# A change to a kernel

A Trainium2 kernel in raw Bass for eight cores. Each change is traced through the code before it is run; then its result is given, and at the end why.

## The inputs

From the reference program:

~~~python
D_MODEL = 1024
BATCH = 8
SEQ = 2048
DEPTH = 1
DEC_BATCH = 128
DEC_SEQ = 1
PAST_LEN = 16384
PAGE_SIZE = 128
N_META = 16
POOL_WIDTH = D_MODEL // 2
POOL_WINDOWS = (2, 4, 8, 16)
POOL_GROUPS = len(POOL_WINDOWS)
POOL_GROUP = POOL_WIDTH // POOL_GROUPS
POOL_MAXW = max(POOL_WINDOWS)
POOL_BUF = POOL_MAXW - 1
HG_HEADS = 4
HG_WIDTH = D_MODEL // 2
HG_DK = 128
HG_DV = HG_WIDTH // HG_HEADS
HG_KTOT = HG_HEADS * HG_DK
HG_CHUNK = 64
D_FF = 4 * D_MODEL
EPS = 1e-6
SPLITS = (POOL_WIDTH, HG_KTOT, HG_KTOT, HG_WIDTH, HG_WIDTH, D_MODEL, D_MODEL)
N_IN = sum(SPLITS)
kernel_name = 'hybrid_pool_hgrn2_meta_decoder_step'
def setup_inputs(seed: int = 0) -> dict:
    key = jax.random.key(seed)
    ks = jax.random.split(key, 20)
    nrm = jax.random.normal
    f32 = jnp.float32
    return {
        'x_prompt': nrm(ks[0], (BATCH, SEQ, D_MODEL), f32),
        'x_sample': nrm(ks[1], (DEC_BATCH, DEC_SEQ, D_MODEL), f32),
        'state_pool': nrm(ks[2], (DEPTH, DEC_BATCH, POOL_BUF, POOL_WIDTH), f32) * 0.5,
        'state_hgrn': nrm(ks[3], (DEPTH, DEC_BATCH, HG_HEADS, HG_DK, HG_DV), f32) * 0.5,
        'meta_tokens': nrm(ks[4], (N_META, D_MODEL), f32),
        'g_mix': 1.0 + 0.02 * nrm(ks[5], (DEPTH, D_MODEL), f32),
        'w_in': nrm(ks[6], (DEPTH, D_MODEL, N_IN), f32) * D_MODEL ** -0.5,
        'w_pool': nrm(ks[7], (DEPTH, POOL_GROUPS, POOL_GROUP, POOL_GROUP), f32) * POOL_GROUP ** -0.5,
        'pool_scale': 1.0 + 0.02 * nrm(ks[8], (DEPTH, POOL_WIDTH), f32),
        'hgrn_lb_logits': 0.5 * nrm(ks[9], (DEPTH + 1, HG_KTOT), f32),
        'g_onorm': 1.0 + 0.02 * nrm(ks[10], (DEPTH, HG_DV), f32),
        'w_a': nrm(ks[11], (DEPTH, POOL_WIDTH, D_MODEL), f32) * POOL_WIDTH ** -0.5,
        'w_b': nrm(ks[12], (DEPTH, HG_WIDTH, D_MODEL), f32) * HG_WIDTH ** -0.5,
        'w_out': nrm(ks[13], (DEPTH, D_MODEL, D_MODEL), f32) * D_MODEL ** -0.5,
        'g_mlp': 1.0 + 0.02 * nrm(ks[14], (DEPTH, D_MODEL), f32),
        'w_up': nrm(ks[15], (DEPTH, D_MODEL, D_FF), f32) * D_MODEL ** -0.5,
        'w_down': nrm(ks[16], (DEPTH, D_FF, D_MODEL), f32) * D_FF ** -0.5,
        'g_final': 1.0 + 0.02 * nrm(ks[17], (D_MODEL,), f32),
    }
~~~

## The kernel

This version passes the check below. Parts that the changes do not touch are left out, as marked.

~~~python
from contextlib import ExitStack
import numpy as np
import concourse.bass as bass
import concourse.mybir as mybir
from concourse.bass_utils import run_bass_kernel_spmd
F32 = mybir.dt.float32
BF16 = mybir.dt.bfloat16
U32 = mybir.dt.uint32
AF = mybir.ActivationFunctionType
ALU = mybir.AluOpType
AXX = mybir.AxisListType.X
EPS = 1e-6
# ... lines 13 to 20 left out
SEMAPHORES = (
    "f_mm", "v_mm", "u_mm", "q_mm", "og_mm", "ga_mm", "ya_mm", "gb_mm", "yb_mm", "o_mm", "x_tr",
    "kt_tr", "A_mm", "U_mm", "O_mm", "ob_tr", "pool_mm", "row_tr", "fold_mm", "so_mm", "sos_tr",
    "up_mm", "down_mm", "ups_mm", "ups_tr",
    "lbs", "exs", "x_sq", "xn", "sf_", "ln_", "ex_", "uext", "q32", "sog", "sga", "sgb", "ktT", "osq", "obT", "h2c",
    "row", "scast", "sosT", "rt", "foldA", "d_yA", "d_sq1", "d_sq2",
    "const", "xn0", "hT", "hB", "scan", "dlt", "kt", "qt", "v_", "sgate", "pstep", "pooled", "hist", "plc", "us_", "plS", "Ev", "AT", "Tst",
# ... lines 28 to 34 stand in the diff
    t = np.arange(128)[None, :]
    psel = np.zeros((128, 4, 8), np.float32)
# ... lines 37 to 42 left out
class Banks:
# ... lines 44 to 51 left out
    def one(self, unit, sem, value):
        b = self.at % self.n
        self.at += 1
        was, self.freed[b] = self.freed[b], (sem, value)
        self.home[unit] = b
        return b, [was] if was else []
# ... lines 58 to 66 left out
def build_program():
    nc = bass.Bass("TRN2", target_bir_lowering=False, dynamic_dma_scratch_size=4096)
    def din(name, shape):
        return nc.dram_tensor(name, shape, F32, kind="ExternalInput").ap()
    def dout(name, shape):
        return nc.dram_tensor(name, shape, F32, kind="ExternalOutput").ap()
# ... lines 73 to 89 left out
    nhp = dout("nhp", [4, 128, 128])
    nps = dout("nps", [16, 15, 512])
# ... lines 92 to 97 stand in the diff
        ps = es.enter_context(nc.psum_tensor("ps", [128, 8, 512], F32))
        S = {n: es.enter_context(nc.semaphore(n)) for n in SEMAPHORES}
# ... lines 100 to 108 left out
        Swdn = [(Sw["gb1"], 32), (S["wa_in"], 32), (S["wb_in"], 32), (Swdn[0], 16), (Swdn[1], 16), (S["wo_in"], 32)]
        Sxs = es.enter_context(nc.semaphore("xs_in"))
        def view(off, n, dt):
            a = arena[:, off // 2:(off + n * (4 if dt == F32 else 2)) // 2]
            return a.bitcast(F32) if dt == F32 else a
# ... lines 114 to 123 left out
        wb = view(take(8192), 4096, BF16).rearrange("p (c n) -> p c n", c=4)
# ... lines 125 to 146 left out
        st = keep(64, F32)
# ... lines 148 to 182 left out
        sog = view(o_sog, 2048, BF16).rearrange("p (t n) -> p t n", t=4)
        o_pt = take(4224)
# ... lines 185 to 191 stand in the diff
        T2 = [view(o_T2 + 2176 * i, 544, F32) for i in range(2)]
        sgb = T2
        o_T3 = take(4 * 2176)
        T3 = [view(o_T3 + 2176 * i, 544, F32) for i in range(4)]
        t2 = T3[0:2]
        osq = [T3[2 + i][:, 0:512] for i in range(2)]
        sga = [keep(544, BF16) for i in range(2)]
# ... lines 199 to 204 stand in the diff
        q32 = T1
        s0 = [view(o_T1 + 2176 * i, 512, F32).rearrange("p (h n) -> p h n", h=4) for i in range(4)]
# ... lines 207 to 239 left out
        def lane(j):
            return slice(32 * j, 32 * j + 32)
        banks = Banks()
# ... lines 243 to 250 left out
        def ci(g, m):
            return 4 * g + m + 1
        def gi(g, m):
            return 8 * g + m + 1
# ... lines 255 to 264 left out
        def bti(k):
            return k + 1
        def hbi(g, t):
            return 4 * g + t + 1
        def hT_of(g):
            return 1 if g == 3 else 0
# ... lines 271 to 276 stand in the diff
            return 544 if g == 0 else 512
        def d0(g):
# ... lines 279 to 287 left out
        def _(h):
            def xt(g, t):
# ... lines 290 to 293 left out
                src = xnsp if t < 0 else xn[t % 2]
# ... lines 295 to 301 left out
                for k in range(8):
                    i = h.transpose(out=o[:, k, 0:rows], in_=src[0:rows, k * 128:(k + 1) * 128], identity=ident_b[0:rows, 0:rows])
                i.then_inc(S["x_tr"], 1)
            def xt_next(g, t):
                b, free = banks.one(("xt", g, t), S["hT"], xi(g, t))
                for f in free:
# ... lines 308 to 313 left out
            def feature(unit, W, m, g, done, sem, value):
                H = hT[g % 2]
                if g == 0:
                    b, free = banks.two(unit, sem, value)
                else:
                    b, free = banks.one(unit, sem, value)
                for f in free:
# ... lines 321 to 329 left out
            def f_unit(g, m):
                if m == 0:
                    h.wait_ge(S["hT"], xi(g, 3))
                feature(("f", g, m), wf[m // 2], m % 2, g, S["f_mm"], S["sf_"], ci(g, m))
            def f_first():
                h.wait_ge(Sw["f"], 16)
                h.wait_ge(S["hT"], 3)
                for half in range(2):
                    for m in range(4):
                        if half == 0 and m == 1:
                            xt(0, 2)
                        if half == 0 and m == 2:
                            h.wait_ge(S["f2_in"], 16)
# ... lines 343 to 351 left out
            def u_unit(g, m):
                if g == 0 and m == 0:
                    h.wait_ge(Sw["u"], 16)
                feature(("u", g, m), wblk[SLOT["u"]], m, g, S["u_mm"], S["uext"], ci(g, m))
            def q_unit(g, m):
                if g == 0 and m == 0:
                    h.wait_ge(Sw["q"], 16)
                feature(("q", g, m), wblk[SLOT["q"]], m, g, S["q_mm"], S["q32"], ci(g, m))
            def ga_unit(g, m):
                if g == 0 and m % 4 == 0:
                    h.wait_ge(Sw[f"ga{m // 4}"], 16)
                feature(("ga", g, m), wblk[SLOT[f"ga{m // 4}"]], m % 4, g, S["ga_mm"], S["sga"], gi(g, m))
            def gb_unit(g, m):
                if g == 0 and m % 4 == 0:
                    h.wait_ge(Sw[f"gb{m // 4}"], 16)
                feature(("gb", g, m), wblk[SLOT[f"gb{m // 4}"]], m % 4, g, S["gb_mm"], S["sgb"], gi(g, m))
            def tokens(unit, W, g, t, done, sem, value):
                H = hT[g % 2]
                c = 0 if t < 0 else base(g) + 128 * t
                b, free = banks.one(unit, sem, value)
                for f in free:
                    h.wait_ge(*f)
                for k in range(8):
                    if t < 0:
                        for j in range(4):
                            i = h.matmul(ps[lane(j), b, 0:128], lhsT=H[:, k, 0:32], rhs=W[:, k, 128 * j:128 * j + 128], start=(k == 0), stop=(k == 7))
# ... lines 378 to 388 left out
            def ya_unit(g, m):
                b, free = banks.one(("ya", g, m), S["ya"], gi(g, m))
                for f in free:
                    h.wait_ge(*f)
                if m == 0:
                    h.wait_ge(S["pooled"], ci(g, 3))
# ... lines 395 to 400 left out
            def yb_unit(g, m):
                b, free = banks.one(("yb", g, m), S["t2"], gi(g, m))
# ... lines 403 to 413 stand in the diff
                h.wait_ge(S["Tst"], 17)
# ... lines 415 to 418 left out
                i.then_inc(S["ya_mm"], 1)
# ... lines 420 to 429 stand in the diff
                    h.wait_ge(S["mrg"], 33)
# ... lines 431 to 435 left out
            def o_unit(g, t, half):
                rows = 128
                b, free = banks.one(("o", g, t, half), S["oadd"], gi(g, 2 * t + half))
                for f in free:
                    h.wait_ge(*f)
                if g == 0 and t == 0 and half == 0:
                    h.wait_ge(S["wo_in"], 16)
                for k in range(8):
                    if t == 0 and half == 0:
                        h.wait_ge(S["mrg"], gi(g, k))
                    i = h.matmul(ps[0:rows, b, :], lhsT=mT[:, k, 128 * t:128 * t + rows], rhs=wo[:, k, half * 512:(half + 1) * 512], start=(k == 0), stop=(k == 7))
                i.then_inc(S["o_mm"], 1)
            def o_first():
                to = []
                for half in range(2):
                    b, free = banks.one(("o", 3, 0, half), S["oadd"], gi(3, half))
                    to.append(b)
                    for f in free:
                        h.wait_ge(*f)
                for ks in (range(6), range(6, 8)):
                    for half in range(2):
                        for k in ks:
                            if half == 0:
                                h.wait_ge(S["mrg"], gi(3, k))
# ... lines 460 to 473 left out
            def r_a(g, t):
                k = 4 * g + t
                c = 32 + 128 * t
                h.wait_ge(S["kt"], ci(g, 3))
# ... lines 478 to 481 left out
                h.wait_ge(S["qt"], ci(g, 3))
                if k < 2:
                    h.wait_ge(*banks.freed[4 + k])
                if k >= 2:
                    h.wait_ge(S["ob"], obi(k - 2))
# ... lines 487 to 491 left out
            def r_o(g, t):
# ... lines 493 to 505 left out
                if k >= 2:
                    h.wait_ge(S["ob"], obi(k - 2))
# ... lines 508 to 511 left out
                    i = h.matmul(pO(k)[:, n, :], lhsT=qt[:, n, c:c + 128], rhs=Smb[k % 2][:, n, :], start=False, stop=(n == 3))
                i.then_inc(S["O_mm"], 1)
# ... lines 514 to 520 stand in the diff
                for n in range(4):
                    i = h.transpose(out=o[:, n, 0:rows], in_=ob[k % 2][0:rows, n * 128:(n + 1) * 128], identity=ident_b[0:rows, 0:rows])
                i.then_inc(S["ob_tr"], 1)
            def rows_out(src, n):
                b, free = banks.one(("row", n), S["row"], n + 1)
                for f in free:
# ... lines 527 to 531 left out
                for k in range(4):
                    i = h.transpose(out=ps[0:16, b, k * 128:(k + 1) * 128], in_=src[:, k, :], identity=ident_f)
                i.then_inc(S["row_tr"], 1)
            def sample_pool():
                b, free = banks.one("spool", S["plc"], 1)
                for f in free:
                    h.wait_ge(*f)
                h.wait_ge(S["st_in"], 32)
                h.wait_ge(S["pk_in"], 16)
                for gg in range(4):
                    for j in range(2):
                        i = h.matmul(ps[lane(gg), b, j * 128:j * 128 + 128], lhsT=pk[0:120, 256:288], rhs=stp_sb[0:120, j, gg * 128:(gg + 1) * 128], start=True, stop=True)
                i.then_inc(S["pool_mm"], 1)
            def sample_pool_turned():
                b, free = banks.one("spoolT", S["plS"], 4)
                for f in free:
# ... lines 548 to 552 left out
            def fold_wa(gg):
                if gg == 0:
                    h.wait_ge(S["wa_in"], 16)
                    h.wait_ge(S["fold1"], 4)
                for half in range(2):
                    b, free = banks.one(("fold", gg, half), S["foldA" if half else "fold"], gg + 1)
                    for f in free:
                        h.wait_ge(*f)
                    h.matmul(ps[:, b, :], lhsT=wpb[:, gg * 128:(gg + 1) * 128], rhs=wa[:, gg, half * 512:(half + 1) * 512], start=True, stop=True).then_inc(S["fold_mm"], 1)
            def sample_o(b):
                h.wait_ge(S["scast"], b + 1)
                if b % 8 == 0:
                    h.wait_ge(S["ob"], obi(4 * (1 + b // 8) + 3))
# ... lines 566 to 568 left out
            def sample_rows():
                b = 4
                h.wait_ge(S["ob"], obi(14))
# ... lines 572 to 575 left out
            def first_recurrence_and_a():
# ... lines 577 to 590 left out
                rows_out(u_s, 0)
                ga_unit(0, 1)
# ... lines 593 to 599 stand in the diff
                r_o(0, 2)
# ... lines 601 to 607 stand in the diff
                ga_unit(0, 5)
# ... lines 609 to 615 stand in the diff
                ya_unit(0, 6)
                xt_next(1, 1)
            def recurrence_and_a(g):
# ... lines 619 to 626 left out
                r_a(g, 1)
                ga_unit(g, 1)
# ... lines 629 to 642 stand in the diff
                r_o(g, 3)
                ya_unit(g, 4)
# ... lines 645 to 651 stand in the diff
                if g < 3:
                    xt_next(g + 1, 1)
# ... lines 654 to 656 left out
            def b_and_samples(g):
                st = 8 * (g - 1) if g in (1, 2) else None
                gb_unit(g, 0)
                r_p(4 * g + 3)
# ... lines 661 to 668 left out
                if g == 3:
                    r_p(16)
# ... lines 671 to 713 left out
            banks.freed[4:] = [(S["ob"], obi(2)), (S["ob"], obi(3)), (S["Tst"], 5), (S["ktT"], kti(3))]
# ... lines 715 to 743 left out
            def up_unit(g, f):
                W = wblk[f // 4]
                c = (f % 4) * 128
                b, free = banks.one(("up", g, f), S["rt"], un(g, f))
# ... lines 748 to 763 left out
            def up_samples_turned():
                b, free = banks.one("upT", S["aTs"], 1)
# ... lines 766 to 822 left out
        def _(h):
            def x_sq(g, t):
                rows = 32 if t < 0 else 128
                z = 48 if t < 0 else 8 * t
                src = xsp if t < 0 else xr[t]
# ... lines 828 to 834 left out
            def x_n(g, t):
                rows = 32 if t < 0 else 128
                z = 48 if t < 0 else 8 * t
                src = xsp if t < 0 else xr[t]
                h.wait_ge(S["x_rs"], rsi(g, t))
                dst = xnsp if t < 0 else xn[t % 2]
# ... lines 841 to 849 left out
                h.activation(out=dst[0:rows, :], in_=src[0:rows, :], func=AF.Copy, scale=st[0:rows, z + 2:z + 3]).then_inc(S["xn"], 1)
            def f_ev(g, m):
                h.wait_ge(S["f_mm"], ci(g, m))
                if g > 0:
                    h.wait_ge(S["qt"], ci(g - 1, m))
                if g == 1 and m == 0:
                    h.wait_ge(S["row_out"], 16)
# ... lines 857 to 866 left out
            def ln(g, m):
                c = 16 if g == 0 else 32
                h.wait_ge(S["sf_"], ci(g, m))
                if m >= 2:
                    h.wait_ge(S["kt"], ci(g, m - 2))
                elif g > 0:
                    h.wait_ge(S["t2"], gi(g - 1, 7))
# ... lines 874 to 876 left out
            def exps(g, m):
# ... lines 878 to 881 left out
                h.wait_ge(S["dlt"], ci(g, m))
# ... lines 883 to 886 left out
                h.wait_ge(S["exs"], 2 * ci(g, m) - 1)
                h.activation(out=T3[m][:, 32:544], in_=T2[i][:, 32:544], func=AF.Exp).then_inc(S["exs"], 1)
                h.wait_ge(S["exs"], 2 * ci(g, m))
                h.activation(out=T2[i][:, c:544], in_=T2[i][:, c:544], func=AF.Exp, scale=-1.0).then_inc(S["ex_"], 1)
            def v_ev(g, t):
# ... lines 892 to 895 left out
                h.activation(out=v[:, t, :], in_=ps[:, banks.home["v", g, t], :], func=AF.Copy).then_inc(S["v_"], 1)
            def u_ev(g, m):
                h.wait_ge(S["u_mm"], ci(g, m))
                b = banks.home["u", g, m]
                if g == 0:
                    h.activation(out=u_s[:, m, :], in_=ps[:, b, 0:16], func=AF.Copy).then_inc(S["us_"], 1)
                h.activation(out=halves(g, uext[m][:, d0(g):544]), in_=wide(g, b), func=AF.Copy).then_inc(S["uext"], 1)
            def q_ev(g, m):
                h.wait_ge(S["q_mm"], ci(g, m))
                h.wait_ge(S["kt"], ci(g, m))
# ... lines 906 to 909 left out
            def og_ev(g, t):
                h.wait_ge(S["og_mm"], ti(g, t))
                b = banks.home["og", g, t]
                if t < 0:
                    for j in range(4):
                        i = h.activation(out=sog_sp[0:32, 128 * j:128 * j + 128], in_=ps[lane(j), b, 0:128], func=AF.Silu)
                    i.then_inc(S["sog"], 1)
                else:
                    if g > 0:
                        h.wait_ge(S["ob"], obi(4 * (g - 1) + t))
                        h.wait_ge(Shb[2 + t // 2], 64 * g)
                    h.activation(out=sog[:, t, :], in_=ps[:, b, :], func=AF.Silu).then_inc(S["sog"], 1)
            def fold_scale():
                h.wait_ge(S["wp_in"], 16)
                h.wait_ge(S["pk_in"], 16)
                for gg in range(4):
                    h.activation(out=wpb[:, gg * 128:(gg + 1) * 128], in_=wpf[:, gg * 128:(gg + 1) * 128], func=AF.Copy, scale=psc[:, gg:gg + 1]).then_inc(S["fold1"], 1)
            def fold_ev(gg):
                h.wait_ge(S["fold_mm"], 2 * gg + 2)
                h.activation(out=wa[:, gg, 512:1024], in_=ps[:, banks.home["fold", gg, 1], :], func=AF.Copy).then_inc(S["foldA"], 1)
            def ga_ev(g, m):
                h.wait_ge(S["ga_mm"], gi(g, m))
                if m >= 2:
                    h.wait_ge(S["ya"], gi(g, m - 2))
# ... lines 934 to 937 left out
            def gb_ev(g, m):
                h.wait_ge(S["gb_mm"], gi(g, m))
                if m >= 2:
                    h.wait_ge(S["t2"], gi(g, m - 2))
                else:
                    h.wait_ge(S["kt"], ci(g, 3))
# ... lines 944 to 947 left out
            def ktT_ev(k):
# ... lines 949 to 952 left out
                h.activation(out=ktT[k % 2][0:rows], in_=psT[0:rows, 0:4, :], func=AF.Copy).then_inc(S["ktT"], 1)
            def o_sq(k):
                h.wait_ge(S["O_mm"], k + 1)
                if k >= 2:
# ... lines 957 to 968 stand in the diff
                h.wait_ge(S["oadd"], gi(g, 2 * t + 1))
                if t >= 2:
                    h.wait_ge(S["hB"], hbi(g, t - 2))
                elif g < 3:
# ... lines 973 to 976 left out
                h.activation(out=out, in_=src[0:rows, :].rearrange("p (k r j) -> p k r j", k=8, r=4), func=AF.Copy).then_inc(S["h2c"], 1)
            def row_ev(n):
# ... lines 979 to 983 left out
                h.activation(out=row[0:16, :], in_=ps[0:16, banks.home["row", n], :], func=AF.Copy).then_inc(S["row"], 1)
            def sample_cast(b):
# ... lines 986 to 990 left out
                h.activation(out=scast[b % 2], in_=s0[b % 4].rearrange("p h n -> p (h n)"), func=AF.Copy).then_inc(S["scast"], 1)
            def sample_osT(i):
                h.wait_ge(S["so_mm"], 8 * (i + 1))
                src = ps[:, 5, 0:64].rearrange("p (h t) -> p h t", h=4)
                h.activation(out=osT[:, :, 8 * i:8 * i + 8], in_=src[:, :, 8 * i:8 * i + 8], func=AF.Copy).then_inc(S["sosT"], 1)
# ... lines 996 to 999 left out
            def first_recurrence_and_a():
# ... lines 1001 to 1014 left out
                row_ev(0)
# ... lines 1016 to 1028 stand in the diff
                o_sq(3)
# ... lines 1030 to 1036 stand in the diff
                x_n(1, 2)
            def recurrence_and_a(g):
# ... lines 1039 to 1051 left out
                ga_ev(g, 1)
                o_sq(k + 1)
# ... lines 1054 to 1060 stand in the diff
                ga_ev(g, 3)
                o_sq(k + 2)
# ... lines 1063 to 1069 stand in the diff
                ga_ev(g, 5)
                o_sq(k + 3)
# ... lines 1072 to 1078 stand in the diff
                if g == 3:
                    row_ev(1)
                    sample_sq()
            def b_and_samples(g):
                st = 8 * (g - 1) if g in (1, 2) else None
                gb_ev(g, 0)
                obT_ev(4 * g + 3)
# ... lines 1086 to 1095 left out
                if g == 3:
                    obT_ev(16)
# ... lines 1098 to 1110 left out
            h.dma_start(out=pk, in_=pack).then_inc(S["pk_in"], 16)
            h.dma_start(out=xsp[0:16, :], in_=xs).then_inc(S["sp_in"], 16)
            h.dma_start(out=xsp[16:32, :], in_=meta).then_inc(S["sp_in"], 16)
# ... lines 1114 to 1180 left out
            def relu(g, f):
                n = un(g, f)
                h.wait_ge(S["up_mm"], 32 * g + f + 1)
                if n == 1:
                    h.wait_ge(S["row_out"], 32)
# ... lines 1186 to 1241 left out
        def _(h):
# ... lines 1243 to 1249 left out
            def hT_ev(g, t):
# ... lines 1251 to 1253 left out
                h.tensor_tensor(out=hT[g % 2][:, :, c:c + rows], in0=o[:, :, 0:rows], in1=gmix.unsqueeze(2).to_broadcast([128, 8, rows]), op=ALU.mult).then_inc(S["hT"], 1)
            def h2_turn(g, t):
                rows = 128 if t < 4 else 32
                h.wait_ge(S["h2c"], ci(g, t))
                if g < 3 and t == 0:
                    h.wait_ge(S["O_mm"], 4 * g + 4)
                if g < 3 and t == 2:
                    h.wait_ge(S["ob"], obi(4 * g + 3))
# ... lines 1262 to 1275 left out
            def v_ev(g, t):
                h.wait_ge(S["v_mm"], ti(g, t))
                b = banks.home["v", g, t]
                if t < 0:
                    for j in range(4):
                        i = h.tensor_copy(out=v_sp[0:32, 128 * j:128 * j + 128], in_=ps[lane(j), b, 0:128])
# ... lines 1282 to 1284 left out
            def sample_f(m):
                h.wait_ge(S["sf_"], m + 1)
                h.tensor_scalar(out=sk[:, m, :], in0=T1[m][:, 0:16], scalar1=oml[:, m:m + 1], scalar2=None, op0=ALU.mult).then_inc(S["sgate"], 1)
                h.wait_ge(S["sgate"], 2 * m + 1)
                h.tensor_scalar(out=sf[:, m, :], in0=sk[:, m, :], scalar1=-1.0, scalar2=1.0, op0=ALU.mult, op1=ALU.add).then_inc(S["sgate"], 1)
            def scan(g, m):
                c = 16 if g == 0 else 32
                h.wait_ge(S["ln_"], ci(g, m))
                if g > 0 and m < 2:
                    h.wait_ge(S["mrg"], gi(g - 1, 7))
                h.tensor_tensor_scan(out=T3[m][:, c:544], data0=smask[:, c - 16:528], data1=T2[m % 2][:, c:544], initial=0.0, op0=ALU.mult, op1=ALU.add).then_inc(S["scan"], 1)
            def delta(g, m):
# ... lines 1297 to 1299 left out
                h.wait_ge(S["scan"], ci(g, m))
# ... lines 1301 to 1303 left out
            def k_(g, m):
                c = 16 if g == 0 else 32
                h.wait_ge(S["ex_"], ci(g, m))
# ... lines 1307 to 1310 left out
                h.scalar_tensor_tensor(out=kt[:, m, c:544], in0=T1[m][:, c:544], scalar=oml[:, m:m + 1], in1=T2[m % 2][:, c:544], op0=ALU.mult, op1=ALU.mult).then_inc(S["kt"], 1)
            def q_(g, m):
                h.wait_ge(S["q32"], ci(g, m))
                h.wait_ge(S["ex_"], ci(g, m))
# ... lines 1315 to 1318 left out
                h.tensor_tensor(out=qt[:, m, 32:544], in0=q32[m][:, 32:544], in1=T3[m][:, 32:544], op=ALU.mult).then_inc(S["qt"], 1)
            def decay(g):
                h.wait_ge(S["ex_"], ci(g, 3))
# ... lines 1322 to 1324 left out
                h.tensor_tensor(out=E, in0=D1, in1=D2[:, :, 0:4], op=ALU.mult).then_inc(S["Ev"], 1)
# ... lines 1326 to 1328 left out
            def pool_end(g, m):
                u, w = uext[m], WINDOWS[m]
                h.wait_ge(S["padd"], ci(g, m))
                h.scalar_tensor_tensor(out=poolT[:, m, 0:512], in0=ptmp[PEND[m]][:, 16:528], scalar=1.0 / w, in1=u[:, 32:544], op0=ALU.mult, op1=ALU.subtract).then_inc(S["pooled"], 1)
# ... lines 1333 to 1336 left out
            def smb(k):
# ... lines 1338 to 1341 left out
                h.tensor_tensor(out=Smb[k % 2], in0=T, in1=E[:, :, k % 4:k % 4 + 1].to_broadcast([128, 4, 128]), op=ALU.mult).then_inc(S["Smb"], 1)
# ... lines 1343 to 1356 left out
                h.tensor_reduce(out=st[0:rows, z:z + 4], in_=osq[k % 2][0:rows, :].rearrange("p (h n) -> p h n", h=4), axis=AXX, op=ALU.add).then_inc(S["red"], 1)
            def norm2(k):
# ... lines 1359 to 1374 stand in the diff
                if m == 0:
                    h.wait_ge(S["hist"], ci(g, 3))
                h.tensor_tensor(out=mT[:, m, 0:512], in0=ps[:, banks.home["ya", g, m], :], in1=sga[m % 2][:, base(g):base(g) + 512], op=ALU.mult).then_inc(S["ya"], 1)
            def yb_ev(g, m):
                h.wait_ge(S["yb_mm"], gi(g, m))
# ... lines 1380 to 1385 stand in the diff
                src = ps[:, 6, 0:128].rearrange("p (m t) -> p m t", m=8)
                h.tensor_tensor(out=mT[:, :, 512:528], in0=src, in1=ga_s, op=ALU.mult).then_inc(S["yas"], 1)
            def yb_samples():
                h.wait_ge(S["yb_mm"], 33)
                h.wait_ge(S["mrg"], 32)
                src = ps[:, 7, 0:128].rearrange("p (m t) -> p m t", m=8)
                h.tensor_tensor(out=t2[0][:, 0:128].rearrange("p (m t) -> p m t", m=8), in0=src, in1=gb_s, op=ALU.mult).then_inc(S["ybs"], 1)
# ... lines 1393 to 1404 left out
            def o_add(g, t, half):
                rows = 128
                dst = xr[t]
                h.wait_ge(S["o_mm"], gi(g, 2 * t + half))
# ... lines 1409 to 1411 left out
                x = dst[0:rows, half * 512:(half + 1) * 512]
                h.tensor_tensor(out=x, in0=ps[0:rows, b, :], in1=x, op=ALU.add).then_inc(S["oadd"], 1)
            def sample_kv(b):
                vb = vrow[b % 8 // 4][:, 512 * (b % 4):512 * (b % 4) + 512]
                h.wait_ge(S["vs_in"], 32 * (b // 8 + 1))
                h.wait_ge(S["sfm"], b + 1)
                for n in range(4):
                    i = h.scalar_tensor_tensor(out=s0[b % 4][:, n, :], in0=vb[:, n * 128:(n + 1) * 128], scalar=sk[:, n, b:b + 1], in1=s0[b % 4][:, n, :], op0=ALU.mult, op1=ALU.add)
# ... lines 1420 to 1423 left out
            def sample_pool():
# ... lines 1425 to 1427 left out
                for gg, w in enumerate(WINDOWS):
                    u2, o2 = (a[:, gg, :].rearrange("p (j t) -> p j t", j=2) for a in (u_s, pool_s))
                    h.scalar_tensor_tensor(out=o2, in0=u2, scalar=1.0 / w - 1.0, in1=sums[:, :, 40 * gg:40 * gg + 8], op0=ALU.mult, op1=ALU.add).then_inc(S["plS"], 1)
# ... lines 1431 to 1433 left out
            def recurrence_and_a(g):
# ... lines 1435 to 1446 left out
                norm1(k)
# ... lines 1448 to 1453 stand in the diff
                A_ev(k + 2)
                ya_ev(g, 1)
# ... lines 1456 to 1461 stand in the diff
                A_ev(k + 3)
# ... lines 1463 to 1465 left out
                    sample_pool()
# ... lines 1467 to 1472 stand in the diff
                ya_ev(g, 5)
# ... lines 1474 to 1479 left out
                if g == 3:
                    h.wait_ge(S["Tst"], 17)
                    h.wait_ge(S["Sm"], 16)
                    h.tensor_tensor(out=Sm, in0=T, in1=D2[:, :, 4:5].to_broadcast([128, 4, 128]), op=ALU.mult).then_inc(S["fin"], 1)
                    norm1(16)
                    norm2(16)
            def b_and_samples(g):
                st = 8 * (g - 1) if g in (1, 2) else None
                if g == 0:
                    h.wait_ge(S["wb_in"], 16)
                    h.tensor_scalar(out=wb, in0=wb, scalar1=gon[:, 0:1], scalar2=None, op0=ALU.mult).then_inc(S["foldb"], 1)
# ... lines 1491 to 1521 left out
            h.wait_ge(S["pk_in"], 16)
# ... lines 1523 to 1526 left out
            h.scalar_tensor_tensor(out=xn[1], in0=xr[1], scalar=1.0 / 1024.0, in1=xr[1], op0=ALU.mult, op1=ALU.mult, accum_out=st[:, 8:9]).then_inc(S["x_sqd"], 1)
# ... lines 1528 to 1535 left out
            h.tensor_scalar(out=oml, in0=lb, scalar1=-1.0, scalar2=1.0, op0=ALU.mult, op1=ALU.add)
# ... lines 1537 to 1690 left out
        def _(h):
# ... lines 1692 to 1712 left out
                h.tensor_tensor(out=mT[:, m, 0:512], in0=mT[:, m, 0:512], in1=t2[m % 2][:, 0:512], op=ALU.add).then_inc(S["mrg"], 1)
# ... lines 1714 to 1742 left out
            def pool_sums(g, m):
# ... lines 1744 to 1749 left out
                src, off, k, j = u, 0, 1, PSTART[m]
                while k < w:
# ... lines 1752 to 1761 left out
                    src, off, k, j = ptmp[j], 16, 2 * k, j ^ 1
# ... lines 1763 to 1766 left out
            def sample_fm(b):
                h.wait_ge(Ssl[b % 4], 16 * (b // 4 + 1))
                h.wait_ge(S["sgate"], 8)
                h.tensor_tensor(out=s0[b % 4], in0=s0[b % 4], in1=sf[:, :, b:b + 1].to_broadcast([128, 4, 128]), op=ALU.mult).then_inc(S["sfm"], 1)
# ... lines 1771 to 1862 left out
            h.tensor_tensor(out=mT[:, :, 512:528], in0=mT[:, :, 512:528], in1=t2[0][:, 0:128].rearrange("p (m t) -> p m t", m=8), op=ALU.add).then_inc(S["mrg"], 1)
# ... lines 1864 to 1867 left out
            h.wait_ge(S["yb_mm"], 33)
            load_wdn(2)
# ... lines 1870 to 1876 stand in the diff
            h.wait_ge(S["o_mm"], 34)
            load_wdn(5)
# ... lines 1879 to 1895 left out
        def _(h):
            def x_rows(g, t):
                return xp[(4 * g + t) * 128:(4 * g + t + 1) * 128, :]
            def load_n(g, t):
# ... lines 1900 to 1908 left out
                elif g > 1:
                    h.wait_ge(Sx1[t], 16 * (g - 1))
                    h.wait_ge(S["h2c"], ci(g - 2, t))
                h.dma_start(out=xr[t], in_=x_rows(g, t)).then_inc(Sx[t], 16)
            def load_r(g, t):
                if g < 3:
                    h.wait_ge(S["xn"], xni(g + 1, t))
                else:
                    h.wait_ge(Sx1[t], 48)
                    h.wait_ge(S["h2c"], ci(2, t))
                h.dma_start(out=xr[t], in_=x_rows(g, t)).then_inc(Sx[t], 16)
            def store_x1(g, t):
                h.wait_ge(S["oadd"], gi(g, 2 * t + 1))
# ... lines 1922 to 1926 left out
            def store_h2(g, t):
                h.wait_ge(S["hB"], hbi(g, t))
                src = hblk3[t] if g == 3 else hblk[t]
# ... lines 1930 to 1935 stand in the diff
            def load_vs(g):
                h.wait_ge(S["O_mm"], 4 * g + 4)
                if g == 1:
                    h.wait_ge(S["vs_out"], 16)
                for i in range(2):
                    r0 = 8 * (g - 1) + 4 * i
                    h.dma_start(out=vrow[i], in_=vsd[r0:r0 + 4, :].rearrange("(o b) n -> o (b n)", o=1).to_broadcast([128, 2048])).then_inc(S["vs_in"], 16)
            def load_s0(b):
                if b % 8 == 0:
                    h.wait_ge(S["qt"], ci(1 + b // 8, 3))
                    if b == 0:
                        h.wait_ge(S["row_out"], 16)
# ... lines 1948 to 1954 left out
            def load_h2(g):
# ... lines 1956 to 1959 left out
                elif g < 3:
# ... lines 1961 to 1963 left out
            def load_d(g, t):
# ... lines 1965 to 1970 left out
                if g == 0:
                    h.wait_ge(Sx1[t], 64)
                    h.wait_ge(S["h2c"], ci(3, t))
# ... lines 1974 to 1976 left out
            def store_y(g, t):
                r0 = (4 * g + t) * 128
                h.wait_ge(S["d_y"], dn(g, t) + 1)
                if t == 4:
                    h.dma_start(out=y_s, in_=xsd[0:16, :]).then_inc(S["nps_out"], 16)
# ... lines 1982 to 1986 left out
            h.dma_start(out=wpf, in_=w_poolT).then_inc(S["wp_in"], 16)
            h.wait_ge(Sw["ga0"], 16)
            for j in range(2):
                h.dma_start(out=stp_sb[0:120, j, :], in_=stp[j * 120:(j + 1) * 120, :]).then_inc(S["st_in"], 16)
            for t in range(4):
                load_n(1, t)
# ... lines 1993 to 2000 stand in the diff
                store_h2(g - 1, 0)
# ... lines 2002 to 2011 left out
                if g < 3:
                    load_n(g + 1, 2)
                    load_n(g + 1, 3)
                    st = 8 * (g - 1)
# ... lines 2016 to 2024 stand in the diff
                    load_s0(st + 4)
# ... lines 2026 to 2032 left out
                else:
# ... lines 2034 to 2039 stand in the diff
                    h.dma_start(out=npp, in_=row[1:16, :]).then_inc(S["row_out"], 16)
                    h.wait_ge(S["nhp_out"], 16)
# ... lines 2042 to 2050 left out
            h.dma_start(out=gfin, in_=g_fin.to_broadcast([128, 1024])).then_inc(S["gf_in"], 16)
# ... lines 2052 to 2066 left out
            h.wait_ge(S["row_out"], 32)
            h.wait_ge(S["nps_out"], 32)
            h.wait_ge(S["nhp_out"], 16)
# ... lines 2070 to 2127 left out
~~~

## The check

Each version is built for the chip and then run in the instruction-level simulator with its race detector on. The run must end, and the outputs must be finite and agree with the reference within bounds. A version can fail by a data race, a semaphore race, a deadlock, NaN or inf, wrong values, a read of memory that it has not written, or a refusal by the build. The simulator fills memory that was never written with NaN and refuses most reads of bytes that still belong to an earlier tile. The race detector takes semaphore waits and drains, with what follows from them, as order. Queue order serves between TensorE's matmuls and transposes, except in the row-tile case below; on another engine it does not order a compute instruction's write after an earlier compute instruction's read, whatever the distance. It also counts as data races, when nothing orders them, two engines on one PSUM bank and 32-partition quadrant, reads included; two matmuls from different row tiles of one tiling mode into one bank and quadrant; and two Pool instructions in which different Q7 cores both read or both write the same 16 partitions, the cores being counted from each operand's start partition. A wait on an engine's compute instruction covers its earlier compute instructions. Most reads of SBUF or PSUM bytes last written under another tensor's name are refused, padding included.

## Change 1, to the kernel above

~~~diff
--- before.py
+++ after.py
@@ -28,7 +28,7 @@
     "Smb", "red", "ob", "ya", "t2", "oadd", "x_sqd", "h2g", "fold1", "fold", "foldb", "skv", "fin", "yas", "ybs",
     "aT", "dsum", "d_x", "d_y", "aTs",
     "x_rs", "rstd", "Sm", "mrg", "sfm", "peps", "padd", "gstep", "d_r1", "d_r2",
-    "pk_in", "sp_in", "wp_in", "wa_in", "wb_in", "wo_in", "gf_in", "f2_in", "st_in", "row_out", "nps_out", "nhp_out", "vs_out", "vs_in",
+    "pk_in", "sp_in", "wp_in", "wa_in", "wb_in", "wo_in", "gf_in", "f2_in", "st_in", "row_out", "nps_out", "nhp_out", "vs_out", "vs_in", "obB", "ob_out", "ob_in",
 )
 def _consts():
     s = np.arange(128)[:, None]
@@ -92,6 +92,7 @@
     nhs = dout("nhs", [16, 4, 128, 128])
     x1d = nc.dram_tensor("x1d", [2064, 1024], F32, kind="Internal").ap()
     vsd = nc.dram_tensor("vsd", [16, 512], BF16, kind="Internal").ap()
+    obd = nc.dram_tensor("obd", [12, 128, 512], BF16, kind="Internal").ap()
     h2t = nc.dram_tensor("h2t", [128, 65 * 256], BF16, kind="Internal").ap()
     with ExitStack() as es:
         arena = es.enter_context(nc.sbuf_tensor("arena", [128, TOTAL // 2], BF16))
@@ -185,7 +186,8 @@
         poolT = view(o_pt, 4 * 528, BF16).rearrange("p (c n) -> p c n", c=4)
         xsp = view(o_pt, 1024, F32)
         o_obT = take(4 * 1056)
-        obT = view(o_obT, 4 * 528, BF16).rearrange("p (c n) -> p c n", c=4)
+        obT = view(o_obT, 2048, BF16).rearrange("p (a c n) -> p a c n", a=16, c=4)
+        obTs = view(o_obT + 4096, 64, BF16).rearrange("p (c n) -> p c n", c=4)
         PSTART, PEND = (0, 1, 1, 0), (0, 0, 1, 1)
         ptmp = [view(o_obT + 2112 * i, 528, F32) for i in range(2)]
         o_T2 = take(2 * 2176)
@@ -199,6 +201,7 @@
         AT = [keep(512, BF16).rearrange("p (h n) -> p h n", h=4) for i in range(2)]
         o_ob = take(2048)
         ob = [view(o_ob + 1024 * i, 512, BF16) for i in range(2)]
+        oblk = [view(o_T3 + 2176 * i, 512, BF16) for i in range(2)]
         xnsp = view(o_ob, 1024, BF16)
         o_T1 = take(4 * 2176)
         T1 = [view(o_T1 + 2176 * i, 544, F32) for i in range(4)]
@@ -271,6 +274,10 @@
         def xuse(kind, g):
             n = {"N": 2 * g if g else 1, "R": 2 * g + 3 if g < 3 else 8, "D": 9 + g}[kind]
             return 16 * n
+        def pti(k):
+            return k // 4 + 1 if k < 16 else 5
+        def ooi(k):
+            return 64 * (3 * (k // 4) + k % 4 + 1)
         def obi(k):
             return k + 1
         def allc(g):
@@ -403,11 +410,12 @@
                 for f in free:
                     h.wait_ge(*f)
                 if m == 0:
-                    h.wait_ge(S["obT"], bti(4 * g + 3))
+                    h.wait_ge(S["ob_in"], 48 * (g + 1))
+                    h.wait_ge(S["obT"], pti(4 * g + 3))
                     if g == 0:
                         h.wait_ge(S["foldb"], 1)
                 for c in range(4):
-                    i = h.matmul(ps[:, b, :], lhsT=wb[:, c, m * 128:(m + 1) * 128], rhs=obT[:, c, 0:512], start=(c == 0), stop=(c == 3))
+                    i = h.matmul(ps[:, b, :], lhsT=wb[:, c, m * 128:(m + 1) * 128], rhs=obT[:, :, c, :], start=(c == 0), stop=(c == 3))
                 i.then_inc(S["yb_mm"], 1)
             def ya_samples():
                 b = 6
@@ -420,10 +428,10 @@
             def yb_samples():
                 b = 7
                 h.wait_ge(S["ktT"], kti(15))
-                h.wait_ge(S["obT"], bti(16))
+                h.wait_ge(S["obT"], pti(16))
                 for m in range(8):
                     for c in range(4):
-                        i = h.matmul(ps[:, b, 16 * m:16 * m + 16], lhsT=wb[:, c, m * 128:(m + 1) * 128], rhs=obT[:, c, 512:528], start=(c == 0), stop=(c == 3))
+                        i = h.matmul(ps[:, b, 16 * m:16 * m + 16], lhsT=wb[:, c, m * 128:(m + 1) * 128], rhs=obTs[:, c, :], start=(c == 0), stop=(c == 3))
                 i.then_inc(S["yb_mm"], 1)
             def o_samples(half):
                 if half == 0:
@@ -514,7 +522,7 @@
             def r_p(k):
                 rows = 128 if k < 16 else 16
                 h.wait_ge(S["ob"], obi(k))
-                b, free = banks.one(("obT", k), S["obT"], bti(k))
+                b, free = banks.one(("obT", k), S["obT"], pti(k))
                 for f in free:
                     h.wait_ge(*f)
                 o = ps[:, b, :].bitcast(BF16).rearrange("p (k n) -> p k n", k=8)
@@ -593,7 +601,6 @@
                 ya_unit(0, 0)
                 r_o(0, 1)
                 ga_unit(0, 2)
-                r_p(0)
                 r_a(0, 2)
                 ya_unit(0, 1)
                 ga_unit(0, 3)
@@ -601,7 +608,6 @@
                 ya_unit(0, 2)
                 sample_pool()
                 ga_unit(0, 4)
-                r_p(1)
                 r_a(0, 3)
                 ya_unit(0, 3)
                 sample_pool_turned()
@@ -609,7 +615,6 @@
                 r_o(0, 3)
                 ya_unit(0, 4)
                 ga_unit(0, 6)
-                r_p(2)
                 ya_unit(0, 5)
                 xt_next(1, 0)
                 ga_unit(0, 7)
@@ -629,14 +634,12 @@
                 ya_unit(g, 0)
                 r_o(g, 1)
                 ga_unit(g, 2)
-                r_p(4 * g)
                 r_a(g, 2)
                 ya_unit(g, 1)
                 ga_unit(g, 3)
                 r_o(g, 2)
                 ya_unit(g, 2)
                 ga_unit(g, 4)
-                r_p(4 * g + 1)
                 r_a(g, 3)
                 ya_unit(g, 3)
                 ga_unit(g, 5)
@@ -645,7 +648,6 @@
                 if g < 3:
                     xt_next(g + 1, 0)
                 ga_unit(g, 6)
-                r_p(4 * g + 2)
                 ya_unit(g, 5)
                 ga_unit(g, 7)
                 ya_unit(g, 6)
@@ -957,12 +959,14 @@
                     h.wait_ge(S["red"], k - 1)
                 h.activation(out=osq[k % 2], in_=ps[:, 4 + k % 2, :], func=AF.Square, scale=128.0 ** -0.5).then_inc(S["osq"], 1)
             def obT_ev(k):
-                rows, c = (128, 128 * (k % 4)) if k < 16 else (16, 512)
-                h.wait_ge(S["ob_tr"], bti(k))
-                if k < 16 and k % 4 == 0:
+                h.wait_ge(S["ob_tr"], pti(k))
+                if k < 16:
                     h.wait_ge(S["pooled"], ci(k // 4, 3))
                 o = ps[:, banks.home["obT", k], :].bitcast(BF16).rearrange("p (k n) -> p k n", k=8)
-                h.activation(out=obT[:, :, c:c + rows], in_=o[:, 0:4, 0:rows], func=AF.Copy).then_inc(S["obT"], 1)
+                if k < 16:
+                    h.activation(out=obT[:, 12:16].rearrange("p a c n -> p c a n"), in_=o[:, 0:4, :].rearrange("p c (a n) -> p c a n", a=4), func=AF.Copy).then_inc(S["obT"], 1)
+                else:
+                    h.activation(out=obTs, in_=o[:, 0:4, 0:16], func=AF.Copy).then_inc(S["obT"], 1)
             def h2c(g, t):
                 rows = 128 if t < 4 else 16
                 src = xr[t] if t < 4 else xsr
@@ -1016,13 +1020,11 @@
                 ga_ev(0, 1)
                 o_sq(1)
                 ga_ev(0, 2)
-                obT_ev(0)
                 ktT_ev(2)
                 ga_ev(0, 3)
                 o_sq(2)
                 x_sq(1, 0)
                 ga_ev(0, 4)
-                obT_ev(1)
                 ktT_ev(3)
                 x_sq(1, 1)
                 ga_ev(0, 5)
@@ -1030,7 +1032,6 @@
                 x_n(1, 0)
                 x_sq(1, 2)
                 ga_ev(0, 6)
-                obT_ev(2)
                 x_n(1, 1)
                 x_sq(1, 3)
                 ga_ev(0, 7)
@@ -1054,7 +1055,6 @@
                 if nxt:
                     x_n(g + 1, 0)
                 ga_ev(g, 2)
-                obT_ev(k)
                 ktT_ev(k + 2)
                 if nxt:
                     x_sq(g + 1, 1)
@@ -1063,7 +1063,6 @@
                 if nxt:
                     x_n(g + 1, 1)
                 ga_ev(g, 4)
-                obT_ev(k + 1)
                 ktT_ev(k + 3)
                 if nxt:
                     x_sq(g + 1, 2)
@@ -1072,7 +1071,6 @@
                 if g in (1, 2):
                     x_n(g + 1, 2)
                 ga_ev(g, 6)
-                obT_ev(k + 2)
                 if nxt:
                     x_sq(g + 1, 3)
                 ga_ev(g, 7)
@@ -1359,16 +1357,31 @@
                 rows, z = (128, 32 + 8 * (k % 2)) if k < 16 else (16, 48)
                 g, t = k // 4, k % 4
                 h.wait_ge(S["rstd"], k + 1)
-                if k >= 2:
-                    h.wait_ge(S["ob_tr"], bti(k - 2))
+                if k >= 2 and t == 1:
+                    h.wait_ge(S["ob_tr"], pti(k - 2))
+                elif k >= 2:
+                    h.wait_ge(S["obB"], 3 * ((k - 2) // 4) + (k - 2) % 4 + 1)
                 if k < 16:
                     h.wait_ge(S["sog"], ti(g, t))
                     src, gate = ps[:, 4 + k % 2, :], sog[:, t, :]
                 else:
                     src, gate = ps[0:16, 4, :], sog_sp[0:16, :]
                 for n in range(4):
-                    i = h.scalar_tensor_tensor(out=ob[k % 2][0:rows, n * 128:(n + 1) * 128], in0=src[:, n * 128:(n + 1) * 128], scalar=st[0:rows, z + 4 + n:z + 5 + n], in1=gate[:, n * 128:(n + 1) * 128], op0=ALU.mult, op1=ALU.mult)
+                    x, y = src[:, n * 128:(n + 1) * 128], gate[:, n * 128:(n + 1) * 128]
+                    out = ob[k % 2][0:rows, n * 128:(n + 1) * 128]
+                    if k < 16 and t < 3:
+                        x, y = x.rearrange("p (j r) -> p j r", j=4), y.rearrange("p (j r) -> p j r", j=4)
+                        out = ob[k % 2].rearrange("p (j c r) -> p j c r", j=4, c=4)[:, :, n, :]
+                    i = h.scalar_tensor_tensor(out=out, in0=x, scalar=st[0:rows, z + 4 + n:z + 5 + n], in1=y, op0=ALU.mult, op1=ALU.mult)
                 i.then_inc(S["ob"], 1)
+            def ob_turn(k):
+                g, t = k // 4, k % 4
+                h.wait_ge(S["ob"], obi(k))
+                if t == 0 and g > 0:
+                    h.wait_ge(S["mrg"], gi(g - 1, 7))
+                if t == 2:
+                    h.wait_ge(S["ob_out"], ooi(k - 2))
+                h.transpose(out=oblk[t % 2], in_=ob[k % 2]).then_inc(S["obB"], 1)
             def ya_ev(g, m):
                 h.wait_ge(S["ya_mm"], gi(g, m))
                 h.wait_ge(S["sga"], gi(g, m))
@@ -1380,6 +1393,8 @@
                 h.wait_ge(S["sgb"], gi(g, m))
                 if m >= 2:
                     h.wait_ge(S["mrg"], gi(g, m - 2))
+                else:
+                    h.wait_ge(S["ob_out"], ooi(4 * g + 2))
                 h.tensor_tensor(out=t2[m % 2][:, 0:512], in0=ps[:, banks.home["yb", g, m], :], in1=sgb[m % 2][:, base(g):base(g) + 512], op=ALU.mult).then_inc(S["t2"], 1)
             def ya_samples():
                 h.wait_ge(S["ya_mm"], 33)
@@ -1448,6 +1463,7 @@
                 A_ev(k + 1)
                 norm2(k)
                 ya_ev(g, 0)
+                ob_turn(k)
                 T_(k + 1)
                 smb(k + 2)
                 norm1(k + 1)
@@ -1456,6 +1472,7 @@
                 norm2(k + 1)
                 T_(k + 2)
                 ya_ev(g, 2)
+                ob_turn(k + 1)
                 smb(k + 3)
                 if g == 0:
                     pool_copy()
@@ -1467,6 +1484,7 @@
                 norm2(k + 2)
                 T_(k + 3)
                 ya_ev(g, 4)
+                ob_turn(k + 2)
                 if g in (1, 2):
                     hT_ev(g + 1, 0)
                 norm1(k + 3)
@@ -1870,7 +1888,7 @@
             h.wait_ge(S["mrg"], 33)
             h.wait_ge(S["osq"], 17)
             h.wait_ge(S["red"], 17)
-            h.wait_ge(S["ob_tr"], bti(16))
+            h.wait_ge(S["ob_tr"], pti(16))
             h.wait_ge(S["row_out"], 32)
             load_wdn(3)
             load_wdn(4)
@@ -1930,6 +1948,18 @@
                 dst = h2t.rearrange("(r j) (b n) -> b j r n", r=4, n=256)
                 for a in range(1 if t == 4 else 4):
                     h.dma_start(out=dst[16 * g + 4 * t + a], in_=src[lane(a), :].rearrange("p (r n) -> p r n", r=4)).then_inc(Shb[t % 4], 16)
+            def store_ob(k):
+                n = 3 * (k // 4) + k % 4
+                h.wait_ge(S["obB"], n + 1)
+                dst = obd[n].rearrange("(j r) (i n) -> i r j n", j=4, i=4)
+                for i in range(4):
+                    h.dma_start(out=dst[i], in_=oblk[k % 4 % 2][lane(i), :].rearrange("p (j n) -> p j n", j=4)).then_inc(S["ob_out"], 16)
+            def load_ob(k):
+                n = 3 * (k // 4) + k % 4
+                h.wait_ge(S["ob_out"], ooi(k))
+                if k % 4 == 0:
+                    h.wait_ge(S["pooled"], ci(k // 4, 3))
+                h.dma_start(out=obT[:, 4 * (k % 4):4 * (k % 4) + 4].rearrange("p a c n -> p (a c n)"), in_=obd[n]).then_inc(S["ob_in"], 16)
             def store_vs():
                 h.wait_ge(S["v_"], 5)
                 h.dma_start(out=vsd, in_=v_sp[0:16, :]).then_inc(S["vs_out"], 16)
@@ -1993,8 +2023,16 @@
             h.wait_ge(S["row"], 1)
             h.dma_start(out=nps[:, 14, :], in_=row[0:16, :]).then_inc(S["row_out"], 16)
             store_vs()
-            for t in range(4):
-                load_r(0, t)
+            store_ob(0)
+            store_ob(1)
+            load_ob(0)
+            load_r(0, 0)
+            store_ob(2)
+            load_ob(1)
+            load_r(0, 1)
+            load_ob(2)
+            load_r(0, 2)
+            load_r(0, 3)
             h.dma_start(out=nps[:, 0:14, :], in_=stp.rearrange("(b r) c -> b r c", r=15)[:, 1:15, :]).then_inc(S["nps_out"], 16)
             for g in range(1, 4):
                 store_x1(g - 1, 0)
@@ -2016,9 +2054,15 @@
                     for i in range(4):
                         load_s0(st + i)
                     load_r(g, 0)
+                    store_ob(4 * g)
                     load_r(g, 1)
+                    store_ob(4 * g + 1)
+                    load_ob(4 * g)
                     load_vs(g)
                     load_r(g, 2)
+                    store_ob(4 * g + 2)
+                    load_ob(4 * g + 1)
+                    load_ob(4 * g + 2)
                     load_r(g, 3)
                     store_s0(st)
                     store_s0(st + 1)
@@ -2034,6 +2078,12 @@
                     load_h2(0)
                     for t in range(4):
                         load_r(3, t)
+                    store_ob(12)
+                    store_ob(13)
+                    load_ob(12)
+                    store_ob(14)
+                    load_ob(13)
+                    load_ob(14)
                     h.wait_ge(S["fin"], 1)
                     h.dma_start(out=nhp.rearrange("a k v -> k a v"), in_=Sm).then_inc(S["nhp_out"], 16)
                     h.wait_ge(S["row"], 2)
~~~

### Trace

1. Inventory, in diff order.
 - Semaphores `obB`, `ob_out`, `ob_in` are added. DRAM tensor `obd` [12,128,512] bf16 is added.
 - `obT` becomes [p,16,4,32] (4096 bytes) and `obTs` takes 128 bytes after it. `oblk[0..1]` (1024 bytes each) lie over `T3[0]`, `T3[1]`, that is, over `t2`.
 - `pti` and `ooi` are added as counts.
 - `yb_unit` waits for `ob_in` and `pti`, with `rhs=obT[:, :, c, :]`. `yb_samples` reads `obTs`.
 - `r_p` and `obT_ev` for tiles t=0..2 are removed; only t=3 and k=16 remain.
 - `norm2` gets new waits and, for t<3, a permuted `ob`. `ob_turn` is new on VectorE.
 - `yb_ev` waits on `ob_out`. Pool's wait on `ob_tr` becomes `pti(16)`.
 - SP gets `store_ob` and `load_ob`, placed in the first group, in g=1,2 and in g=3.

2. Space. `o_obT = take(4 * 1056)` is 4224 bytes, and 4096 + 128 = 4224, so both views fit exactly. `oblk` needs 1024 of 2176 bytes. The arena does not grow.

3. Is the layout right? For t<3, `norm2` puts head n, feature 32j+r at `ob` column 128j+32n+r. A 32×32 block transpose gives `oblk[32i+r, 128j+32c+t']` = token 32i+t', head c, feature 32j+r. `store_ob` writes lane i to `obd` row 32j+r, columns 128i+32c+t'. `load_ob` reads that as (a c n) with a=4t+i, so the feature is on the partition and the token is 32a+t'. For t=3, `obT_ev` copies "p c (a n)" into "p c a n" on blocks 12..15, which agrees. The 16×32 `rhs` counts 512, equal to the bank's columns. Values come out right if the order holds.

4. Are the operands legal? The permuted `norm2` takes one PSUM input and one SBUF input, both starting at partition 0, with a bf16 output in SBUF. The transpose is SBUF to SBUF with both dims multiples of 32. DMA shapes are [32,4,128] on both sides in `store_ob`, with the SBUF partition in dim 0 only, and [128,512] on both sides in `load_ob`. No operand here breaks a rule that the Trainium skill states.

5. Counts for the single transposes. `r_p(3)`, `r_p(7)`, `r_p(11)`, `r_p(15)` and `r_p(16)` make `ob_tr` 1..5, and `pti` gives 1,2,3,4,5. The `norm2` waits are: k=2, `obB` 1; k=3, 2; k=4 (after k=2), 3; k=5, `ob_tr` pti(3)=1; k=6, 3·1+0+1=4; k=16, 3·3+2+1=12. `ob_turn` runs 12 times, and each count belongs to the tile that last used that `ob` slot. These match.

6. Could `ob_turn` overwrite `T3[0]` while `q_` still reads it? Both run on VectorE, where queue order is no order for a write after a read. But `h.wait_ge(S["ob"], obi(k))` waits on a later VectorE instruction than `q_`, which covers it. Pool's earlier reads of `t2` are covered by `mrg gi(g-1,7)`.

7. Could a load into `obT` meet `ptmp`, which shares its bytes? `load_ob` of t=0 waits for `pooled ci(g,3)`, the last `pool_end`, and the later loads issue from SP after that. `obT_ev` has its own wait, and `obT_ev(16)` follows `obT_ev(15)` on ScalarE. The waits of `pool_sums` are in lines left out.

8. Is there a cycle through SP? In group 0, `ob_turn(2)` waits for `ob_out`, which needs only `store_ob(0)`, issued once `ob_turn(0)` is done. `store_ob(2)` comes after `load_r(0,0)`, which needs `x_n(1,0)`, and nothing printed makes that depend on `store_ob(2)`. In g=1, `store_ob(4)` follows `load_r(1,0)`, and `load_vs` needs O_mm 8, which does not wait on `store_ob(6)`. No cycle is seen in the printed lines; in g=3, part of what precedes `store_ob(12)` is left out.

9. Now the `ob_out` count. Each `store_ob` issues four DMAs of +16, so `ooi(0)` = 64·1 = 64, `ooi(1)` = 128, `ooi(2)` = 192. The SP sequence is `store_ob(0)`, `store_ob(1)`, `load_ob(0)`. The second store waits only with `h.wait_ge(S["obB"], n + 1)`, here 2, and not for the first store's completion. So when `load_ob(0)` does `h.wait_ge(S["ob_out"], ooi(k))` with 64, up to eight DMAs worth 128 are in flight on one semaphore.

10. Does the common SP queue force the first four to make up the 64? The Trainium skill, in "DMA: Bandwidth & Descriptors", says completion is not FIFO per issuing engine, and that two DMAs in flight sharing one semaphore let the later one's engine completions fill the earlier one's count. It asks for one semaphore per in-flight slot. Three DMAs of tile 0 plus one of tile 1 give 64 as well. Nothing closes this: the wait of 64 can be met by different increments.

11. The same count guards VectorE: `if t == 2: h.wait_ge(S["ob_out"], ooi(k - 2))` with k=2 waits for 64 before overwriting `oblk[0]`, while `store_ob(1)` may be adding to it. In a middle group, `store_ob(4)`, `load_r(1,1)`, `store_ob(5)`, `load_ob(4)` wait for ooi(4)=256 with 320 issued. In the last, `store_ob(12)`, `store_ob(13)`, `load_ob(12)` wait for ooi(12)=640 with 704 issued. By contrast, the other ring-like stores printed, `Shb[t % 4]`, `Sx1[t]` and `Ssl[b % 4]`, use one semaphore per slot.

12. Are the remaining totals safe? `yb_ev` for m<2 waits ooi(4g+2) = 192(g+1), everything issued through that group, so it is exact. `load_ob(2)` waits 192 with 192 issued, also exact. `ob_in` 48(g+1) is the whole of a group's three loads. Only the intermediate waits are loose.

13. Weighing. Layout, counts, aliasing and operands hold. The fault is that intermediate values of `ob_out` are waited on while a second store's increments are unordered with them. It is met first at `load_ob(0)` and `ob_turn(2)` in group 0. A consequence is that `obd[0]` may be read early or `oblk[0]` overwritten early, a data race that stems from the same wait. The ambiguous wait itself exists whatever the timing, because neither store waits for the other. The forecast is a semaphore race, with a data race on `obd` or `oblk` as the second possibility.

Verdict before the run: it fails with a semaphore race (chance of passing: 9 in 100).

### Result

The version failed with a semaphore race.

~~~text
SemaphoreRace: SP (I-9480) waits for semaphore $213 ob_out >= 64, which can be met by SP (I-9471) (incremented it to 16), SP (I-9472) (incremented it to 32), SP (I-9473) (incremented it to 48), SP (I-9474) (incremented it to 64) and also by SP (I-9476) (incremented it to 80), SP (I-9477) (incremented it to 96), SP (I-9478) (incremented it to 112), SP (I-9479) (incremented it to 128): on hardware the wait may pass after either.
~~~

## Trying a fix

Steps 9 to 11 found this: SP I-9480 is `load_ob(0)`'s wait for `ob_out >= 64`; I-9471 to I-9474 are `store_ob(0)`, I-9476 to I-9479 `store_ob(1)`. Each store must wait for the earlier total, `64 * n`, which orders later increments for every group and for `ob_turn` too.

~~~diff
--- before.py
+++ after.py
@@ -1952,4 +1952,6 @@
                 n = 3 * (k // 4) + k % 4
                 h.wait_ge(S["obB"], n + 1)
+                if n:
+                    h.wait_ge(S["ob_out"], 64 * n)
                 dst = obd[n].rearrange("(j r) (i n) -> i r j n", j=4, i=4)
                 for i in range(4):
~~~

Every `store_ob` now issues after all earlier stores have landed, so 64, 128 and each later threshold can be met only by the counted increments, on SP and VectorE alike. The wait needs only DMAs already issued, so it adds no cycle, semaphore or space. The main risk is a fault the first one hid: `ptmp` against the loads, a left-out wait on `obT` still counting seventeen, or the changed bank rotation. Chance of passing: 85 in 100.

The patched version passed the check.

The run confirms that the added wait removes the reported race and that nothing else fails the check; the patched version was not run on a chip. The patch cures the fault but orders more than needed, giving up the overlap of a group's second and third stores with the one before. "Each store must wait" is too strong: one semaphore per `oblk` slot would also do, and a group's first store was already ordered by the last `load_ob`.

## Why change 1 failed

The Trainium skill's "DMA: Bandwidth & Descriptors" decides it: DMAs in flight together can fill one count between them, and issue order on one queue gives no completion order. Before the change no such stream existed: TensorE transposed these tiles and ScalarE copied them into `obT`. On a chip, `load_ob(0)` may read `obd[0]` early, and `ob_turn(2)` may overwrite `oblk[0]` while it is being stored (not run).

The trace in hindsight. Steps 9 and 10 decided it. Recounted: 256 against 320 and 640 against 704 in step 11, 192(g+1) in step 12, and the `ob_tr` and `obB` counts in step 5 all hold.

Step 11's comparison with `Sx1[t]` and `Ssl[b % 4]` rests on left-out lines, since only their waits are printed. It also calls all three stores: `sample_fm` waits for 16 per use of `Ssl[b % 4]` before it updates `s0[b % 4]`, so that one appears to count the loads of `s0`.

Step 7 left `pool_sums` open and step 8 the start of g=3. The failing run's message concerns group 0 only, and the patched version, with those parts unchanged, shows neither doubt as a fault under the checker. The second fault named, early access to `obd` or `oblk`, comes from the waits on that same count, in `load_ob` for `obd` and in `ob_turn` for `oblk`, and is absent in the patched version.

To carry over. When a change adds a pipelined DMA stream, compare each intermediate wait with the total issued by then on that semaphore: if the wait is below that total and a later store can be in flight before the earlier one's full count has been waited for, give them separate semaphores, make the later store wait for that count before it is issued, or wait for the total.
